# A change to a kernel

A Trainium2 kernel in raw Bass. Each change is traced through the code before it is run; then its result is given, and at the end why.

## The inputs

From the reference program:

~~~python
D_MODEL = 1024
BATCH = 1
SEQ = 512
DEPTH = 2
MEM_LEN = 256
HEAD_DIM = 64
DA_HEADS = 4
DA_V_DIM = 2 * HEAD_DIM
GQ_HEADS = 8
GQ_KV_HEADS = 2
GQ_REP = GQ_HEADS // GQ_KV_HEADS
MX_HEADS = 4
MX_HEAD_DIM = 128
BRANCH_W = 512
N_BRANCHES = 3
GRID_W = 64
ROPE_THETA = 10000.0
Q_BLOCK = 128
NORM_EPS = 1e-6
N_GROUPS = 4
EXPERTS_PER_GROUP = 8
N_EXPERTS = N_GROUPS * EXPERTS_PER_GROUP
TOP_K = 2
D_EXPERT = 512
MOE_BLOCK = 128
IN_WIDTHS = (DA_HEADS * 2 * HEAD_DIM,
             DA_HEADS * 2 * HEAD_DIM,
             DA_HEADS * DA_V_DIM,
             GQ_HEADS * HEAD_DIM,
             GQ_KV_HEADS * HEAD_DIM,
             GQ_KV_HEADS * HEAD_DIM,
             MX_HEADS * MX_HEAD_DIM,
             N_BRANCHES * D_MODEL)
D_IN = sum(IN_WIDTHS)
kernel_name = 'hybrid_diffattn_axialgqa_memxattn_hiermoe'
F32 = jnp.float32
_drawn_inputs = setup_inputs
def setup_inputs(seed: int = 0) -> dict:
    key = jax.random.key(seed)
    ks = jax.random.split(key, 32)
    def nrm(k, shape, scale):
        return jax.random.normal(k, shape, F32) * scale
    def gain(k, shape):
        return 1.0 + 0.02 * jax.random.normal(k, shape, F32)
    D = D_MODEL
    return {
        'x': nrm(ks[0], (BATCH, SEQ, D), 1.0),
        'mem': nrm(ks[1], (BATCH, MEM_LEN, D), 1.0),
        'mem_norm_g': gain(ks[2], (D,)),
        'w_mem_kv': nrm(ks[3], (D, 2 * MX_HEADS * MX_HEAD_DIM), D ** -0.5),
        'norm1_g': gain(ks[4], (DEPTH, D)),
        'w_in': nrm(ks[5], (DEPTH, D, D_IN), D ** -0.5),
        'lam_q1': nrm(ks[6], (DEPTH, HEAD_DIM), 0.1),
        'lam_k1': nrm(ks[7], (DEPTH, HEAD_DIM), 0.1),
        'lam_q2': nrm(ks[8], (DEPTH, HEAD_DIM), 0.1),
        'lam_k2': nrm(ks[9], (DEPTH, HEAD_DIM), 0.1),
        'subln_g': gain(ks[10], (DEPTH, DA_V_DIM)),
        'q_norm_g': gain(ks[11], (DEPTH, HEAD_DIM)),
        'k_norm_g': gain(ks[12], (DEPTH, HEAD_DIM)),
        'w_up_a': nrm(ks[13], (DEPTH, BRANCH_W, D), BRANCH_W ** -0.5),
        'w_up_b': nrm(ks[14], (DEPTH, BRANCH_W, D), BRANCH_W ** -0.5),
        'w_up_c': nrm(ks[15], (DEPTH, BRANCH_W, D), BRANCH_W ** -0.5),
        'w_out': nrm(ks[16], (DEPTH, D, D), D ** -0.5),
        'norm2_g': gain(ks[17], (DEPTH, D)),
        'w_router_group': nrm(ks[18], (DEPTH, D, N_GROUPS), D ** -0.5),
        'b_router_group': nrm(ks[19], (DEPTH, N_GROUPS), 0.01),
        'w_router_expert': nrm(ks[20], (DEPTH, D, N_EXPERTS), D ** -0.5),
        'b_router_expert': nrm(ks[21], (DEPTH, N_EXPERTS), 0.01),
        'w_exp_gate': nrm(ks[22], (DEPTH, N_EXPERTS, D, D_EXPERT), D ** -0.5),
        'w_exp_up': nrm(ks[23], (DEPTH, N_EXPERTS, D, D_EXPERT), D ** -0.5),
        'w_exp_down': nrm(ks[24], (DEPTH, N_EXPERTS, D_EXPERT, D), D_EXPERT ** -0.5),
        'final_norm_g': gain(ks[25], (D,)),
    }
def setup_inputs(seed=0):
    import zlib
    import numpy as np
    out = dict(_drawn_inputs(seed))
    spreads = {}
    factors = {'mem_norm_g': 4.774,
     'q_norm_g': 5.048,
     'k_norm_g': 5.954,
     'b_router_group': 4.12,
     'b_router_expert': 3.202,
     'final_norm_g': 7.845,
     'lam_q2': 4.334,
     'subln_g': 2.837}
    for name, (base, spread) in spreads.items():
        noise = np.random.default_rng([zlib.crc32(name.encode()), seed]).standard_normal(out[name].shape)
        drawn = base * np.exp(spread * noise) if base else spread * noise
        out[name] = __import__('jax').numpy.asarray(drawn.astype(out[name].dtype))
    for name, factor in factors.items():
        out[name] = (out[name] * factor).astype(out[name].dtype)
    return out
~~~

## The kernel

This version passes the check below. Parts that the changes do not touch are left out, as marked.

~~~python
import math
from contextlib import ExitStack
import numpy as np
import concourse.bass as bass
from concourse import mybir
F32 = mybir.dt.float32
F32R = mybir.dt.float32r
I32 = mybir.dt.int32
ALU = mybir.AluOpType
ACT = mybir.ActivationFunctionType
AX = mybir.AxisListType
P = 128
D = 1024
SEQ = 512
DEPTH = 2
MEM = 256
HD = 64
GRID_W = 64
EPS = 1e-6
NG, EPG = 4, 8
NE = NG * EPG
TOPK = 2
FE = 512
KT = D // P
TT = SEQ // P
SLOTS = SEQ * TOPK
CAP = 96
MAXOV = SLOTS // CAP
NSMALL = 13 * DEPTH + 9
QW = 256
NQ = SLOTS // QW
AQ, AK, AV, BQ, BK, BV, CQ, GL = 0, 512, 1024, 1536, 2048, 2176, 2304, 2816
RING = 6
MEM_SLOTS = (5, 4)
DENSE_PANELS = (
    ("in", AQ, 512, "dv", 8), ("in", AK, 512, "dv", 8), ("in", AV, 512, "da", 8),
# ... lines 37 to 43 left out
ND = len(DENSE_PANELS)
PANEL_AT = {n: j for j, n in enumerate(("aq", "ak", "av", "gate0", "", "up0", "bq", "bkv", "gate1", "", "up1",
                                        "cq", "gate2", "", "up2", "out0", "out1")) if n}
PER_DV = sum(n for *_, kind, n in DENSE_PANELS if kind == "dv")
PER_DA = sum(n for *_, kind, n in DENSE_PANELS if kind == "da")
FIRST_DA = 6
UPS_DV = [sum(p[4] for p in DENSE_PANELS[:PANEL_AT[f"up{br}"] + 1] if p[3] == "dv") for br in range(3)]
CW = 256
CHUNKS = [(j, c) for j, p in enumerate(DENSE_PANELS) for c in range(p[2] // CW)]
NC = len(CHUNKS)
def used_after(l, j, c=None):
    kind, n = DENSE_PANELS[j][3:]
    before = sum(p[4] for p in DENSE_PANELS[:j] if p[3] == kind)
    parts = max(DENSE_PANELS[j][2] // CW, 1)
    return kind, (PER_DV * l if kind == "dv" else FIRST_DA + PER_DA * l) + before + n * (parts if c is None else c + 1) // parts
DRING = 2
PARTS_SLOT, LOW_SLOT, GATE_SLOT = 2, 4, 5
EXPERT_SLOTS = ((5, 1, 0), (3, 2, 4))
OVER_SLOTS = (5, 3, 2)
def dense_slot(l, j):
    slot = j % DRING
    return slot, l * len(range(slot, ND, DRING)) + j // DRING + 1
ITEMS = [(br, j, t) for br in range(3) for j in (range(4) if br < 2 else range(2)) for t in range(TT)]
BRANCH_ITEMS = [[n for n, it in enumerate(ITEMS) if it[0] == br] for br in range(3)]
NI = len(ITEMS)
def build(nc, a, out):
    with ExitStack() as ctx:
        return _build(nc, ctx, a, out)
def _build(nc, ctx, a, out):
    def sem(name):
        return ctx.enter_context(nc.semaphore(name))
    def sb(name, shape, dt=F32):
        return ctx.enter_context(nc.sbuf_tensor(name, shape, dt))
    KB = 1024
# ... lines 78 to 82 left out
    ring = [nc.alloc_sbuf_tensor_at(f"ring{i}", [P, 4096], F32, offset=ring_base + i * 16 * KB) for i in range(RING)]
    xres = sb("xres", [P, TT, D])
# ... lines 85 to 95 left out
    gcols = sb("gcols", [P, 2 * DEPTH + 1, KT])
# ... lines 97 to 120 left out
    wts = sb("wts", [P, 2, TT])
    def at(name, shape, kb, dt=F32):
        size = 4 * int(np.prod(shape[1:]))
        assert kb * KB + size <= arena_kb * KB, name
        return nc.alloc_sbuf_tensor_at(name, shape, dt, offset=base + int(kb * KB))
# ... lines 126 to 136 left out
    wH = [nc.alloc_sbuf_tensor_at(f"wH{i}", [P, KT, CW], F32R, offset=ring_base + (PARTS_SLOT + i) * 16 * KB) for i in range(2)]
    wL = [nc.alloc_sbuf_tensor_at(f"wL{i}", [P, KT, CW], F32R, offset=ring_base + ((PARTS_SLOT + i) * 16 + 8) * KB) for i in range(2)]
# ... lines 139 to 162 left out
    gath = at("gath", [P, 2 * TT, D], 16)
# ... lines 164 to 182 left out
    bank = [ctx.enter_context(nc.psum_tensor(f"bank{i}", [P, 512], F32)) for i in range(8)]
    ybuf = nc.dram_tensor("ybuf", [SLOTS + CAP, D], F32, kind="Internal").ap()
    consts_in = sem("consts_in")
    x_in = sem("x_in")
    mem_in = sem("mem_in")
    ident_in = sem("ident_in")
    mem_gain_in = sem("mem_gain_in")
    const_made = sem("const_made")
    mem_w_in = [sem(f"mem_w_in{i}") for i in range(2)]
    loaded = [sem(f"loaded{i}") for i in range(DRING)]
    high_done = sem("high_done")
    split_done = sem("split_done")
    exp_loaded = [sem(f"exp_loaded{i}") for i in range(RING)]
    ss_done = sem("ss_done")
    std_done = sem("std_done")
    xn_ready = sem("xn_ready")
    nt_done = sem("nt_done")
    nt_out = sem("nt_out")
    dv_done = sem("dv_done")
    dv_free = sem("dv_free")
    da_done = sem("da_done")
    da_free = sem("da_free")
# ... lines 205 to 236 left out
    gate_done = sem("gate_done")
    silu_done = sem("silu_done")
    up_done = sem("up_done")
# ... lines 240 to 246 left out
    ov = [{n: sem(f"ov_{n}{l}") for n in ("l0", "l1", "l2", "gate", "silu", "up", "hid", "steps", "high", "split", "down", "yout", "store", "over")}
          for l in range(DEPTH)]
    y_all = sem("y_all")
    gathered = [sem(f"gathered{i}") for i in range(2 * TT)]
    combined = sem("combined")
    fin = sem("fin")
    out_sem = sem("out_sem")
    vs = sem("vs")
    asm = sem("asm")
    lam_d = sem("lam_d")
    lam_e = sem("lam_e")
    fing_in = sem("fing_in")
    fing = at("fing", [P, D], 48)
    yfin = at("yfin", [P, 2, D], 52)
    block = ctx.enter_context(nc.Block())
    def wait(eng, s, n):
        if not isinstance(n, int) or n > 0:
            eng.wait_ge(s, n)
    def used(l, j, c=None):
        kind, n = used_after(l, j, c)
        return (dv_done if kind == "dv" else da_done), n
    def panel_free(l, j):
        if DENSE_PANELS[j][0] == "up":
            return used(l, j)
        return split_done, NC * l + sum(q <= j for q, _ in CHUNKS)
    def slot_free(l, s):
        if s == GATE_SLOT:
            return dv_free, PER_DV * l + UPS_DV[2]
        if s == LOW_SLOT:
            return used(l, ND - 1)
        if s >= PARTS_SLOT:
            return used(l, *CHUNKS[max(n for n in range(NC) if n % 2 == s - PARTS_SLOT)])
        return panel_free(l, max(j for j in range(ND) if j % DRING == s))
    def wide(t, c):
        return t[:, 0:KT * c].rearrange("p (k c) -> p k c", k=KT)
    @block.sync
    def _(sp):
        def col(v, n):
            return v.rearrange("(k p) -> p k", p=P)
        def dense_load(l, j):
            kind, c0, width = DENSE_PANELS[j][:3]
            s, _ = dense_slot(l, j)
            if kind == "in":
                dst, src = wide(ring[s], width), a["w_in"][l, :, c0:c0 + width].rearrange("(k p) c -> p k c", p=P)
            elif kind == "out":
                dst, src = wide(ring[s], width), a["w_out"][l, :, c0:c0 + width].rearrange("(k p) c -> p k c", p=P)
            else:
                w = (a["w_up_a"], a["w_up_b"], a["w_up_c"])[c0]
                dst, src = ring[s][:].rearrange("p (k c) -> p k c", k=4), w[l].rearrange("(k p) c -> p k c", p=P)
            sp.dma_start(dst, src).then_inc(loaded[s], 16)
        sp.dma_start(memx[:], a["mem"].rearrange("b (t p) d -> p (b t) d", p=P)).then_inc(mem_in, 16)
        sp.dma_start(ident[:], a["ident"]).then_inc(ident_in, 16)
        sp.dma_start(gcols[:, 2 * DEPTH, :], col(a["mem_norm_g"], KT), allow_slow_non_contiguous=True).then_inc(mem_gain_in, 16)
        for n in range(2):
            sp.dma_start(wide(ring[MEM_SLOTS[n]], 512), a["w_mem_kv"][:, n * 512:(n + 1) * 512].rearrange(
                "(k p) c -> p k c", p=P)).then_inc(mem_w_in[n], 16)
        dense_load(0, 0)
        sp.dma_start(xres[:], a["x"].rearrange("b (t p) d -> p (b t) d", p=P)).then_inc(x_in, 16)
        small = []
        def load(dst, src):
            small.append(sp.dma_start(dst, src, allow_slow_non_contiguous=True).then_inc(consts_in, 16))
        for l in range(DEPTH):
            load(gcols[:, 2 * l, :], col(a["norm1_g"][l], KT))
# ... lines 310 to 329 left out
        dense_load(0, 1)
        def dense_loads(l, js):
            for j in js:
                if j >= DRING:
                    sp.wait_ge(*panel_free(l, j - DRING))
                else:
                    sp.wait_ge(down_split, 4 * (NE * l - 1))
                dense_load(l, j)
        for l in range(DEPTH):
            dense_loads(l, range(DRING, ND))
            def expert_loads(i):
                for b in range(2):
                    e = 2 * i + b
                    ei = slice(e, e + 1) if isinstance(e, int) else bass.ds(e, 1)
                    for k, w in enumerate((a["w_exp_gate"], a["w_exp_up"], a["w_exp_down"])):
                        s = EXPERT_SLOTS[b][k]
                        if isinstance(i, int):
                            sp.wait_ge(*slot_free(l, s))
                        else:
                            E = NE * l + e - 2
                            sp.wait_ge(*((gate_done, E + 1), (up_done, 2 * E + 2), (down_split, 4 * E + 4))[k])
                        sp.dma_start(ring[s][:].rearrange("p (k c) -> p k c", c=w.shape[3]),
                                     w[l, ei].rearrange("e (k p) c -> p (e k) c", p=P)).then_inc(exp_loaded[s], 16)
            expert_loads(0)
            with sp.Fori(1, NE // 2) as i:
                expert_loads(i)
            if l + 1 < DEPTH:
                dense_loads(l + 1, range(DRING))
            sp.wait_ge(up_done, 2 * NE * (l + 1))
            sp.wait_ge(tab_ready, l + 1)
            nov = sp.value_load(ovn[0:1, 0:1], min_val=0, max_val=MAXOV)
            with sp.If(nov > 0):
                with sp.Fori(0, nov) as i:
                    e = sp.value_load(ove[0:1, bass.ds(i, 1)], min_val=0, max_val=NE - 1)
                    for k, w in enumerate((a["w_exp_gate"], a["w_exp_up"], a["w_exp_down"])):
                        s = OVER_SLOTS[k]
                        o = ov[l]
                        sp.wait_ge(*((o["gate"], i + 1), (o["up"], 2 * i + 2), (o["down"], 4 * i + 4))[k])
                        sp.dma_start(ring[s][:].rearrange("p (k c) -> p k c", c=w.shape[3]),
                                     w[l, bass.ds(e, 1)].rearrange("e (k p) c -> p (e k) c", p=P)
                                     ).then_inc(ov[l][f"l{k}"], 16)
            sp.nop()
        for t in range(TT):
            sp.wait_ge(fin, t + 1)
            sp.dma_start(out[0, t * P:(t + 1) * P, :], yfin[:, t % 2, :]).then_inc(out_sem, 16)
            sp.wait_ge(out_sem, 16 * (t + 1))
    @block.gpsimd
    def _(pool):
        for l in range(DEPTH):
            if l:
                pool.wait_ge(ov[l - 1]["over"], 1)
            for n, (j, ch) in enumerate(CHUNKS):
                if n >= 2:
                    pool.wait_ge(*used(l, *CHUNKS[n - 2]))
                s, count = dense_slot(l, j)
                pool.wait_ge(loaded[s], 16 * count)
                w = wide(ring[s], DENSE_PANELS[j][2])[:, :, ch * CW:(ch + 1) * CW]
                pool.tensor_copy(wH[n % 2][:], w).then_inc(high_done, 1)
                pool.wait_ge(high_done, NC * l + n + 1)
                pool.tensor_tensor(wL[n % 2][:], w, wH[n % 2][:].bitcast(F32), ALU.subtract).then_inc(split_done, 1)
            pool.wait_ge(y_all, l + 1)
            for t in range(TT):
                for j in range(2):
                    pool.indirect_dma_start(
                        out=gath[:, 2 * t + j, :], out_offset=None, in_=ybuf[0:SLOTS, :],
                        in_offset=bass.IndirectOffsetOnAxis(ap=desti[:, j, t:t + 1], axis=0),
                    ).then_inc(gathered[2 * t + j], 16)
        pool.wait_ge(combined, DEPTH * TT)
        pool.dma_start(fing[:], a["final_norm_g"].rearrange("(o d) -> o d", o=1).broadcast_to([P, D])).then_inc(fing_in, 16)
    all_consts = 16 * NSMALL
    norm_tiles = {"mem": 0}
    for l in range(DEPTH):
        norm_tiles["n1", l] = 2 + 8 * l
        norm_tiles["n2", l] = 2 + 8 * l + 4
    norm_tiles["fin"] = 2 + 8 * DEPTH
    @block.tensor
    def _(pe):
        cnt_ = {"dv": 0, "da": 0, "tr": 0, "perm": 0, "chunk": 0}
        def chunk():
            n = cnt_["chunk"]
            cnt_["chunk"] += 1
            pe.wait_ge(split_done, n + 1)
            return wH[n % NC % 2], wL[n % NC % 2]
        def product(dst, lhs, rhs, k):
            (lH, lL), (rH, rL) = lhs, rhs
            pe.matmul(dst, lH, rH, start=(k == 0), stop=False)
            pe.matmul(dst, lH, rL, start=False, stop=False)
            return pe.matmul(dst, lL, rH, start=False, stop=(k == KT - 1))
        def dense(kind, lhs, rhs, n, cols):
            c = cnt_[kind]
            cnt_[kind] += 1
            done, free, b = (dv_done, dv_free, 0) if kind == "dv" else (da_done, da_free, 2)
            wait(pe, free, c - 1)
            for k in range(n):
                mm = pe.matmul(bank[b + c % 2][:, 0:cols], lhs(k), rhs(k), start=(k == 0), stop=(k == n - 1))
            return mm.then_inc(done, 1)
        def split_dense(kind, lhs, rhs, cols):
            c = cnt_[kind]
            cnt_[kind] += 1
            done, free, b = (dv_done, dv_free, 0) if kind == "dv" else (da_done, da_free, 2)
            wait(pe, free, c - 1)
            for k in range(KT):
                mm = product(bank[b + c % 2][:, 0:cols], lhs(k), rhs(k), k)
            mm.then_inc(done, 1)
        def norm_transposes(key, tiles):
            g0 = norm_tiles[key]
            for t in tiles:
                g = g0 + t
                pe.wait_ge(xn_ready, g + 1)
                wait(pe, nt_out, g - 1)
                for k in range(KT):
                    tr = pe.transpose(bank[4 + 2 * (g % 2) + k // 4][:, (k % 4) * P:(k % 4 + 1) * P],
                                      xn[:, g % 2, k * P:(k + 1) * P], ident[:])
                tr.then_inc(nt_done, 1)
        def head_transposes():
            r = cnt_["tr"]
            cnt_["tr"] += 1
            pe.wait_ge(rope_ready, r + 1)
            wait(pe, tr_out, r - 1)
            for k in range(2):
                tr = pe.transpose(bank[4 + r % 2][:, k * P:(k + 1) * P], roped[:, r % 2, k * P:(k + 1) * P], ident[:])
            tr.then_inc(tr_done, 1)
        def by_tokens(kind, chunks, between):
            for ch in range(chunks):
                H, L = chunk()
                for t in range(TT):
                    tok = slice(t * P, (t + 1) * P)
                    split_dense(kind, lambda k: (hH[:, k, tok], hL[:, k, tok]), lambda k: (H[:, k, :], L[:, k, :]), CW)
                    between(TT * ch + t)
        def by_features(groups):
            for f in range(groups):
                if f % 2 == 0:
                    H, L = chunk()
                cols = slice(f % 2 * P, (f % 2 + 1) * P)
                split_dense("da", lambda k: (H[:, k, cols], L[:, k, cols]), lambda k: (hH[:, k, :], hL[:, k, :]), 512)
        def attention(l, br):
# ... lines 466 to 481 left out
            def gate_part(q):
                for x in range(64 // len(items) * q, 64 // len(items) * (q + 1)):
                    f, k = x // KT, x % KT
                    if x % (2 * KT) == 0:
                        gate_w[0] = chunk()
                    if k == 0:
                        wait(pe, da_free, cnt_["da"] - 1)
                    H, L = (w[:, k, f % 2 * P:(f % 2 + 1) * P] for w in gate_w[0])
                    mm = product(bank[2 + cnt_["da"] % 2][:], (H, L), (hH[:, k, :], hL[:, k, :]), k)
                    if k == KT - 1:
                        mm.then_inc(da_done, 1)
                        cnt_["da"] += 1
            def turn(n):
                pe.wait_ge(p_ready, n + 1)
                wait(pe, pt_out, n)
                maps = 1 if br == 0 else 2
                nk = 4 if br < 2 else 2
                for m in range(maps):
                    for k in range(nk):
                        tr = pe.transpose(bank[4 + m][:, k * P:(k + 1) * P], prob[:, 2 * (n % 2) + m, k * P:(k + 1) * P], ident[:])
                tr.then_inc(pt_done, 1)
# ... lines 503 to 529 left out
        def ups(l, br):
            s, count = dense_slot(l, PANEL_AT[f"up{br}"])
            pe.wait_ge(loaded[s], 16 * count)
            up = ring[s][:].rearrange("p (k c) -> p k c", k=4)
            if br == 0:
                pe.wait_ge(sub_out, 4 * (l + 1))
            else:
                pe.wait_ge(o_out, l * NI + BRANCH_ITEMS[br][-1] + 1)
            for f in range(KT):
                dense("dv", lambda k: up[:, k, f * P:(f + 1) * P], lambda k: oT[:, k, :], 4, 512)
# ... lines 540 to 554 left out
        for l in range(DEPTH):
            n1 = norm_tiles["n1", l]
            norm_transposes(("n1", l), range(2))
            pe.wait_ge(nt_out, n1 + 1)
            def after_query(i):
                if i < 2:
                    norm_transposes(("n1", l), [i + 2])
                if i < 3:
                    pe.wait_ge(nt_out, n1 + i + 2)
                for _ in range((0, 0, 1, 2)[i] if i < 4 else 1):
                    head_transposes()
# ... lines 566 to 619 left out
            def expert(i, b):
                E = NE * l + b + 2 * i
                panels = EXPERT_SLOTS[b]
                s0 = pe.value_load(sidx[0:1, bass.ds(2 * i + b, 1)] if not isinstance(i, int) else sidx[0:1, b:b + 1],
                                   min_val=0, max_val=SLOTS)
                wg, wu = (ring[s] for s in panels[:2])
                one_expert(s0, wg, wu, b, [(exp_loaded[s], 16 * (NE // 2 * l + i + 1)) for s in panels[:2]],
                           silu_free=(silu_done, E - 1), hid_free=(hid_done, 2 * (E - 1)), hid_at=(hid_done, 2 * E),
                           y_free=(y_out, 2 * E), split_at=(down_split, 4 * E), done=(gate_done, up_done, down_done))
            def one_expert(s0, wg, wu, b, arrive, silu_free, hid_free, hid_at, y_free, split_at, done):
# ... lines 630 to 646 left out
                for f in range(4):
# ... lines 648 to 650 left out
                    H, L = dH[f % 3], dL[f % 3]
# ... lines 652 to 673 left out
            pe.sem_inc(o["over"], 1)
    @block.scalar
    def _(act):
        c = {"da": 0, "tr": 0}
        made = {}
        def own(s):
            made[s.name] = made.get(s.name, 0) + 1
            act.wait_ge(s, made[s.name])
        def squares(key, nt, src, ready):
            g0 = norm_tiles[key]
            for t in range(nt):
                ready(t)
                act.activation(junk[:], src(t), ACT.Square, accum_out=ss[:, t:t + 1]).then_inc(ss_done, 1)
                own(ss_done)
                act.activation(std[:, t:t + 1], ss[:, t:t + 1], ACT.Sqrt, scale=1.0 / D, bias=eps[:, 0:1]).then_inc(std_done, 1)
                own(std_done)
        def dense_out(dst, cols):
            n = c["da"]
            c["da"] += 1
            act.wait_ge(da_done, n + 1)
            act.activation(dst, bank[2 + n % 2][:, 0:cols], ACT.Copy).then_inc(da_free, 1)
            own(da_free)
        def heads_out(dst, tok):
            n = c["tr"]
            c["tr"] += 1
            act.wait_ge(tr_done, n + 1)
            act.activation(dst[:, :, tok], bank[4 + n % 2][:, 0:2 * P].rearrange("p (b t) -> p b t", b=2),
                           ACT.Copy).then_inc(tr_out, 1)
            own(tr_out)
# ... lines 703 to 719 left out
            def exps(n):
                for m in range(2):
                    act.wait_ge(bias_ready, 2 * n + m + 1)
                    wait(act, pt_done, n - 1)
                    act.activation(prob[:, 2 * (n % 2) + m, 0:cols], bank[m][:, 0:cols], ACT.Exp,
                                   bias=nbias[:, 2 * (n % 2) + m:2 * (n % 2) + m + 1], scale=scale,
                                   accum_out=rowsum[:, 2 * (n % 2) + m:2 * (n % 2) + m + 1]).then_inc(exp_done, 1)
                    own(exp_done)
            def turned(n):
                act.wait_ge(pt_done, n + 1)
                wait(act, pv_done, n)
                for m in range(maps_t):
                    ins = act.activation(pT[:, m, 0:nk, :], bank[4 + m][:, 0:nk * P].rearrange("p (k t) -> p k t", k=nk), ACT.Copy)
                ins.then_inc(pt_out, 1)
                own(pt_out)
# ... lines 735 to 749 left out
            def gate_out(f):
                g = c["da"]
                c["da"] += 1
                act.wait_ge(da_done, g + 1)
                if f == 0:
                    wait(act, dv_free, PER_DV * l + UPS_DV[br - 1] if br else 0)
                act.activation(gates_s[:, f, :], bank[2 + g % 2][:], ACT.Copy).then_inc(da_free, 1)
                own(da_free)
# ... lines 758 to 766 left out
        def sigmoids():
            for f in range(KT):
                act.activation(gates_s[:, f, :], gates_s[:, f, :], ACT.Sigmoid).then_inc(gate_ready, 1)
                own(gate_ready)
        for l in range(DEPTH):
            if l:
                squares(("n1", l), TT, lambda t: xres[:, t, :], lambda t: act.wait_ge(combined, (l - 1) * TT + t + 1))
            def turned_tile(i):
                h = i // TT % 2 * 2
                heads_out((qT if i < 2 * TT else kT)[:, h:h + 2], slice(i % TT * P, (i % TT + 1) * P))
# ... lines 777 to 785 left out
            for h in range(4):
                act.wait_ge(sub_turned, 4 * l + h + 1)
                act.activation(oT[:, h, :], bank[4 + h][:], ACT.Copy, scale=subg[:, l:l + 1]).then_inc(sub_out, 1)
                own(sub_out)
            sigmoids()
# ... lines 791 to 803 left out
            sigmoids()
            squares(("n2", l), TT, lambda t: xres[:, t, :], lambda t: act.wait_ge(dv_free, PER_DV * (l + 1) - TT + t + 1))
            act.wait_ge(nt_out, norm_tiles["n2", l] + TT)
            for t in range(TT):
                act.activation(xnH[:, t, :], xres[:, t, :], ACT.Copy, scale=rstd[:, t:t + 1]).then_inc(xn_high, 1)
                own(xn_high)
            act.wait_ge(gd_ready, 2 * l + 1)
# ... lines 811 to 815 left out
            for q in range(NQ):
                for k in range(KT):
                    g = (NQ * l + q) * KT + k
                    act.wait_ge(perm_done, g + 1)
                    act.activation(hsT[:, k, q * QW:(q + 1) * QW], bank[4 + g % 4][:, 0:QW], ACT.Copy,
                                   scale=gcols[:, 2 * l + 1, k:k + 1]).then_inc(perm_out, 1)
                    own(perm_out)
            act.wait_ge(starts_ready, l + 1)
            def window(b, s0, down_w, arrive, gate_at, hid_at, down_at, high, silu, y, store):
                wd = down_w[:].rearrange("p (k c) -> p k c", k=4)
                def high_part(f):
                    wait(act, down_at[0], down_at[1] + (0, -2, -1, 1)[f])
                    act.activation(dH[f % 3][:], wd[:, f, :], ACT.Copy).then_inc(high, 1)
                act.wait_ge(*arrive)
                for f in range(3):
                    high_part(f)
                act.wait_ge(*gate_at)
                wait(act, *hid_at)
                act.activation(gate_s[:, b], bank[b][:, 0:4 * CAP].rearrange("p (f c) -> p f c", f=4), ACT.Silu).then_inc(silu, 1)
                high_part(3)
                act.wait_ge(down_at[0], down_at[1] + 4)
                wait(act, *store)
                for h in range(2):
                    act.activation(ysb[0:CAP, h * 512:(h + 1) * 512], bank[4 + h][0:CAP, :], ACT.Copy).then_inc(y[0], 1)
                act.wait_ge(y[0], y[1] + 2)
                act.dma_start(ybuf[bass.ds(s0, CAP), :], ysb[0:CAP, :]).then_inc(store[0], 16)
            def expert(i, b):
                E = NE * l + 2 * i + b
                s0 = act.value_load(sidx[0:1, bass.ds(2 * i + b, 1)] if not isinstance(i, int) else sidx[0:1, b:b + 1],
                                    min_val=0, max_val=SLOTS)
                slot = EXPERT_SLOTS[b][2]
                window(b, s0, ring[slot], (exp_loaded[slot], 16 * (NE // 2 * l + i + 1)), (gate_done, E + 1),
                       (hid_done, 2 * (E - 1)), (down_done, 4 * E), down_high, silu_done, (y_out, 2 * E), (y_stored, 16 * E))
# ... lines 849 to 856 left out
            act.sem_inc(o["yout"], 2)
            nov = act.value_load(ovn[0:1, 0:1], min_val=0, max_val=MAXOV)
            with act.If(nov > 0):
                with act.Fori(0, nov) as i:
                    s0 = act.value_load(ovs[0:1, bass.ds(i, 1)], min_val=0, max_val=SLOTS)
                    window(0, s0, ring[OVER_SLOTS[2]], (o["l2"], 16 * i + 16), (o["gate"], i + 2), (o["hid"], 2 * i + 2),
                           (o["down"], 4 * i + 4), o["high"], o["silu"], (o["yout"], 2 * i + 2), (o["store"], 0))
                    act.wait_ge(o["store"], 16 * i + 16)
            act.sem_inc(y_all, 1)
        squares("fin", TT, lambda t: xres[:, t, :], lambda t: act.wait_ge(combined, (DEPTH - 1) * TT + t + 1))
    @block.vector
    def _(dve):
        c = {"dv": 0, "vs": 0, "rope": 0}
        made = {}
        def own(s):
            made[s.name] = made.get(s.name, 0) + 1
            dve.wait_ge(s, made[s.name])
        def v(ins):
            c["vs"] += 1
            ins.then_inc(vs, 1)
            dve.wait_ge(vs, c["vs"])
        def norm(key, nt, src, gcol, dst, ready=lambda t: None, between=lambda t: None):
            g0 = norm_tiles[key]
            def normalise(t):
                g = g0 + t
                ready(t)
                dve.wait_ge(std_done, g + 1)
                v(dve.reciprocal(rstd[:, t:t + 1], std[:, t:t + 1]))
                wait(dve, nt_done, g - 1)
                dve.tensor_scalar(xn[:, g % 2, :], src(t), rstd[:, t:t + 1], None, ALU.mult).then_inc(xn_ready, 1)
                own(xn_ready)
            def columns(t):
                g = g0 + t
                dve.wait_ge(nt_done, g + 1)
                for h in range(2):
                    ins = dve.tensor_tensor(dst[:, 4 * h:4 * h + 4, t * P:(t + 1) * P],
                                            bank[4 + 2 * (g % 2) + h][:].rearrange("p (k t) -> p k t", k=4),
                                            gcol[:, 4 * h:4 * h + 4].unsqueeze(2).broadcast_to([P, 4, P]), ALU.mult)
                ins.then_inc(nt_out, 1)
                own(nt_out)
            def split_columns(t):
                g = g0 + t
                tok = slice(t * P, (t + 1) * P)
                dve.wait_ge(nt_done, g + 1)
                for h in range(2):
                    ins = dve.tensor_tensor(scaledT[:, g % 2, 4 * h:4 * h + 4, :],
                                            bank[4 + 2 * (g % 2) + h][:].rearrange("p (k t) -> p k t", k=4),
                                            gcol[:, 4 * h:4 * h + 4].unsqueeze(2).broadcast_to([P, 4, P]), ALU.mult)
                v(ins)
                v(dve.tensor_copy(hH[:, :, tok], scaledT[:, g % 2]))
                dve.tensor_tensor(hL[:, :, tok], scaledT[:, g % 2], hH[:, :, tok].bitcast(F32),
                                  ALU.subtract).then_inc(nt_out, 1)
                own(nt_out)
            normalise(0)
            for t in range(nt):
                if t + 1 < nt:
                    normalise(t + 1)
                if dst is None:
                    split_columns(t)
                else:
                    columns(t)
                if t >= 2:
                    between(t - 2)
        def take_dense():
            n = c["dv"]
            c["dv"] += 1
            dve.wait_ge(dv_done, n + 1)
            return bank[n % 2]
        def rotate(x, cos, sin, nh, dst, free):
            xv = x.rearrange("p (h a c) -> p h a c", a=2, c=32)
            dv = dst.rearrange("p (h a c) -> p h a c", a=2, c=32)
            tv = tmp[:, 0:nh * HD].rearrange("p (h a c) -> p h a c", a=2, c=32)
            dve.tensor_tensor(dv, xv, cos, ALU.mult)
            dve.tensor_tensor(tv[:, :, 0], xv[:, :, 1], sin[:, 0].unsqueeze(1).broadcast_to([P, nh, 32]), ALU.mult)
            ins = dve.tensor_tensor(tv[:, :, 1], xv[:, :, 0], sin[:, 1].unsqueeze(1).broadcast_to([P, nh, 32]), ALU.mult)
            if free:
                ins.then_inc(dv_free, 1)
                own(dv_free)
            else:
                v(ins)
            return dve.tensor_tensor(dst, dst, tmp[:, 0:nh * HD], ALU.add)
# ... lines 938 to 945 left out
        for l in range(DEPTH):
            lv = lamv[:, 4 * l:4 * l + 4, :].rearrange("p (a b) c -> p a b c", b=2)
            v(dve.tensor_tensor(lv[:, :, 0], lv[:, :, 0], lv[:, :, 1], ALU.mult))
            dve.tensor_reduce(lamd[:, 2 * l:2 * l + 2], lv[:, :, 0], AX.X, ALU.add).then_inc(lam_d, 1)
            own(lam_d)
        def lambdas():
            dve.wait_ge(lam_e, 1)
            for l in range(DEPTH):
                v(dve.tensor_tensor(lam[:, l:l + 1], lamd[:, 2 * l:2 * l + 1], lamd[:, 2 * l + 1:2 * l + 2], ALU.subtract))
                v(dve.tensor_tensor(lam[:, l:l + 1], lam[:, l:l + 1], laminit[:, l, 0:1], ALU.add))
                v(dve.tensor_tensor(subg[:, l:l + 1], subg[:, l:l + 1], laminit[:, l, 1:2], ALU.mult))
        def attention(l, br):
# ... lines 958 to 960 left out
            def maxima(n):
                for m in range(2):
                    q = 2 * (n % 2) + m
                    dve.wait_ge(s_done, 2 * n + m + 1)
                    wait(dve, exp_done, 2 * n + m - 3)
                    v(dve.tensor_reduce(mx[:, q:q + 1], bank[m][:, 0:cols], AX.X, ALU.max))
                    dve.tensor_scalar(nbias[:, q:q + 1], mx[:, q:q + 1], -scale, None, ALU.mult).then_inc(bias_ready, 1)
                    own(bias_ready)
            def normalise(n):
                q = 2 * (n % 2)
                dve.wait_ge(exp_done, 2 * n + 2)
                v(dve.reciprocal(rsum[:, q:q + 2], rowsum[:, q:q + 2]))
                p0, p1 = prob[:, q, 0:cols], prob[:, q + 1, 0:cols]
                if br == 0:
                    v(dve.tensor_scalar(p1, p1, rsum[:, q + 1:q + 2], lam[:, l:l + 1], ALU.mult, ALU.mult))
                    ins = dve.scalar_tensor_tensor(out=p0, in0=p0, scalar=rsum[:, q:q + 1], in1=p1, op0=ALU.mult, op1=ALU.subtract)
                else:
                    dve.tensor_scalar(p0, p0, rsum[:, q:q + 1], None, ALU.mult)
                    ins = dve.tensor_scalar(p1, p1, rsum[:, q + 1:q + 2], None, ALU.mult)
                ins.then_inc(p_ready, 1)
                own(p_ready)
            for n in items:
                maxima(n)
                normalise(n)
        def gates(l, br):
            for f in range(KT):
                b = take_dense()
                dve.wait_ge(gate_ready, 24 * l + 8 * br + f + 1)
                to = mergedT[:, f, :] if br == 0 else tmp[:]
                mf = mergedT[:, f, :]
                dve.tensor_tensor(to, gates_s[:, f, :], b[:], ALU.mult).then_inc(dv_free, 1)
                own(dv_free)
                if br:
                    v(dve.tensor_tensor(mf, mf, tmp[:], ALU.add))
                if br == 2:
                    v(dve.tensor_copy(hH[:, f, :], mf))
                    dve.tensor_tensor(hL[:, f, :], mf, hH[:, f, :].bitcast(F32), ALU.subtract).then_inc(merged, 1)
                    own(merged)
        for l in range(DEPTH):
            def rope_a(i):
                t = i % TT
                b = take_dense()
                r = c["rope"]
                c["rope"] += 1
                wait(dve, tr_done, r - 1)
                rotate(b[:, 0:CW], cosA[:, t].unsqueeze(1).unsqueeze(1).broadcast_to([P, 4, 2, 32]), sinA[:, t], 4,
                       roped[:, r % 2, :], True).then_inc(rope_ready, 1)
                own(rope_ready)
            norm(("n1", l), TT, lambda t: xres[:, t, :], gcols[:, 2 * l, :], None, between=rope_a)
            for i in range(2, 4 * TT):
                rope_a(i)
            if l == 0:
                lambdas()
            attention(l, 0)
            dve.wait_ge(sq_root, l + 1)
            v(dve.reciprocal(hsq[:], hsq[:]))
            for h in range(4):
                oh = o_tok[:, TT * h:TT * h + TT, :]
# ... lines 1019 to 1029 left out
            for i in range(3 * TT):
# ... lines 1031 to 1040 left out
                v(dve.tensor_tensor(tmp[:, 0:w], raw[:, 0:w], raw[:, 0:w], ALU.mult))
                dve.tensor_reduce(hss[:, 0:nh], tmp[:, 0:w].rearrange("p (h c) -> p h c", c=HD), AX.X, ALU.add).then_inc(hss_done, 1)
                own(hss_done)
                dve.wait_ge(hstd_done, 3 * TT * l + i + 1)
# ... lines 1045 to 1062 left out
            def add_out(n, t):
                b = take_dense()
                xs = xres[:, t, n * CW:(n + 1) * CW]
                dve.tensor_tensor(xs, xs, b[:, 0:CW], ALU.add).then_inc(dv_free, 1)
                own(dv_free)
            for n in range(3):
# ... lines 1069 to 1079 left out
            def argmax(vals, width, m, sel, cnd):
                v(dve.tensor_reduce(m, vals, AX.X, ALU.max))
                v(dve.tensor_tensor(cnd, vals, m.unsqueeze(2).broadcast_to([P, TT, width]), ALU.is_equal))
                v(dve.tensor_tensor(cnd, cnd, first[:, 0:width].unsqueeze(1).broadcast_to([P, TT, width]), ALU.mult))
                v(dve.tensor_reduce(ex[:], cnd, AX.X, ALU.max))
                v(dve.tensor_tensor(sel, cnd, ex[:].unsqueeze(2).broadcast_to([P, TT, width]), ALU.is_equal))
            lgg = lg[:, :, 0:NG]
            argmax(lgg, NG, m1[:], gsel[:], gt[:])
            dve.tensor_tensor(gt[:], lgg, m1[:].unsqueeze(2).broadcast_to([P, TT, NG]), ALU.subtract).then_inc(gd_ready, 1)
            own(gd_ready)
            v(dve.tensor_scalar(gsel[:], gsel[:], 1.0, 1e30, ALU.subtract, ALU.mult))
# ... lines 1091 to 1096 left out
            argmax(em[:], NE, m2[:], sel2[:], cand[:])
            dve.tensor_tensor(cand[:], sel1[:], sel2[:], ALU.add).then_inc(sel_ready, 1)
            own(sel_ready)
            dve.wait_ge(gexp_done, 2 * l + 1)
            dve.tensor_tensor(m2[:], m2[:], m1[:], ALU.subtract).then_inc(gd_ready, 1)
            own(gd_ready)
            v(dve.tensor_reduce(gp[:], gt[:], AX.X, ALU.add))
            v(dve.reciprocal(gp[:], gp[:]))
            for t in range(TT):
                dve.wait_ge(xn_high, TT * l + t + 1)
                ins = dve.scalar_tensor_tensor(out=xnL[:, t, :], in0=xres[:, t, :], scalar=rstd[:, t:t + 1],
                                               in1=xnH[:, t, :].bitcast(F32), op0=ALU.mult, op1=ALU.subtract)
            ins.then_inc(split_ready, 1)
            own(split_ready)
            dve.wait_ge(gexp_done, 2 * l + 2)
# ... lines 1112 to 1123 left out
            for q in range(NQ):
# ... lines 1125 to 1130 left out
                for t in range(TT):
                    ins = dve.scalar_tensor_tensor(out=pick[:, q % 2, t, :], in0=iota[:], scalar=desth[:, 1, t:t + 1],
                                                   in1=pick[:, q % 2, t, :].bitcast(F32),
                                                   op0=ALU.is_equal, op1=ALU.add)
                ins.then_inc(pick_ready, 1)
                own(pick_ready)
                if q == 1:
# ... lines 1138 to 1153 left out
            def per_e(x):
                return x.unsqueeze(1).broadcast_to(full)
# ... lines 1156 to 1173 left out
            def window(b, down_w, high_at, split, down_at, silu_at, up_at, hid_sem, made_at):
                wd = down_w[:].rearrange("p (k c) -> p k c", k=4)
                def low_part(f):
                    dve.wait_ge(high_at[0], high_at[1] + f + 1)
                    wait(dve, down_at[0], down_at[1] + (0, -2, -1, 1)[f])
                    dve.tensor_tensor(dL[f % 3][:], wd[:, f, :], dH[f % 3][:].bitcast(F32), ALU.subtract).then_inc(split, 1)
                for f in range(3):
                    low_part(f)
                dve.wait_ge(*silu_at)
                for h in range(2):
                    fs = slice(2 * h, 2 * h + 2)
                    dve.wait_ge(up_at[0], up_at[1] + h + 1)
                    dve.tensor_tensor(gate_s[:, b, fs, :], gate_s[:, b, fs, :],
                                      bank[2 + 4 * b + h][:, 0:2 * CAP].rearrange("p (f c) -> p f c", f=2),
                                      ALU.mult).then_inc(hid_whole, 1)
                    dve.wait_ge(hid_whole, made_at + 2 * h + 1)
                    dve.tensor_copy(hidH[:, b, fs, :], gate_s[:, b, fs, :]).then_inc(hid_whole, 1)
                    dve.wait_ge(hid_whole, made_at + 2 * h + 2)
                    dve.tensor_tensor(hidL[:, b, fs, :], gate_s[:, b, fs, :], hidH[:, b, fs, :].bitcast(F32),
                                      ALU.subtract).then_inc(hid_sem, 1)
                low_part(3)
            def expert(i, b):
                E = NE * l + 2 * i + b
                window(b, ring[EXPERT_SLOTS[b][2]], (down_high, 4 * E), down_split, (down_done, 4 * E),
                       (silu_done, E + 1), (up_done, 2 * E), hid_done, 4 * E)
# ... lines 1199 to 1204 left out
            o = ov[l]
            hid_whole = o["steps"]
            dve.sem_inc(o["hid"], 2)
            nov = dve.value_load(ovn[0:1, 0:1], min_val=0, max_val=MAXOV)
            with dve.If(nov > 0):
                with dve.Fori(0, nov) as i:
                    window(0, ring[OVER_SLOTS[2]], (o["high"], 4 * i), o["split"], (o["down"], 4 * i + 4),
                           (o["silu"], i + 1), (o["up"], 2 * i + 2), o["hid"], 4 * i)
            dve.nop()
            for t in range(TT):
                for j in range(2):
                    dve.wait_ge(gathered[2 * t + j], 16 * (l + 1))
                    ins = dve.scalar_tensor_tensor(out=xres[:, t, :], in0=gath[:, 2 * t + j, :], scalar=wts[:, j, t:t + 1],
                                                   in1=xres[:, t, :], op0=ALU.mult, op1=ALU.add)
                    if j == 0:
                        v(ins)
                ins.then_inc(combined, 1)
                own(combined)
        dve.wait_ge(fing_in, 16)
        for t in range(TT):
            dve.wait_ge(std_done, norm_tiles["fin"] + t + 1)
            v(dve.reciprocal(rstd[:, t:t + 1], std[:, t:t + 1]))
            wait(dve, out_sem, 16 * (t - 1))
            dve.scalar_tensor_tensor(out=yfin[:, t % 2, :], in0=xres[:, t, :], scalar=rstd[:, t:t + 1], in1=fing[:],
                                     op0=ALU.mult, op1=ALU.mult).then_inc(fin, 1)
            own(fin)
_INS = ("x", "mem", "mem_norm_g", "w_mem_kv", "norm1_g", "w_in", "lam_q1", "lam_k1", "lam_q2", "lam_k2",
        "subln_g", "q_norm_g", "k_norm_g", "w_up_a", "w_up_b", "w_up_c", "w_out", "norm2_g",
        "w_router_group", "b_router_group", "w_router_expert", "b_router_expert",
        "w_exp_gate", "w_exp_up", "w_exp_down", "final_norm_g")
# ... lines 1235 to 1252 left out
def kernel(**inputs):
# ... lines 1254 to 1258 left out
    for name, arr in given.items():
        arrays[f"in_{name}"] = arr
        aps[name] = nc.dram_tensor(f"in_{name}", arr.shape, mybir.dt.from_np(arr.dtype), kind="ExternalInput").ap()
    result = nc.dram_tensor("result", (1, SEQ, D), F32, kind="ExternalOutput").ap()
# ... lines 1263 to 1266 left out
~~~

## The check

Each version is built for the chip and then run in the instruction-level simulator with its race detector on. The run must end, and the outputs must be finite and agree with the reference within bounds. A version can fail by a data race, a semaphore race, a deadlock, NaN or inf, wrong values, a read of memory that it has not written, or a refusal by the build. The simulator fills memory that was never written with NaN and refuses most reads of bytes that still belong to an earlier tile.

## Change 1, to the kernel above

~~~diff
--- before.py
+++ after.py
@@ -24,7 +24,7 @@
 KT = D // P
 TT = SEQ // P
 SLOTS = SEQ * TOPK
-CAP = 96
+CAP = 84
 MAXOV = SLOTS // CAP
 NSMALL = 13 * DEPTH + 9
 QW = 256
@@ -192,6 +192,8 @@
     loaded = [sem(f"loaded{i}") for i in range(DRING)]
     high_done = sem("high_done")
     split_done = sem("split_done")
+    first_high = sem("first_high")
+    first_split = sem("first_split")
     exp_loaded = [sem(f"exp_loaded{i}") for i in range(RING)]
     ss_done = sem("ss_done")
     std_done = sem("std_done")
@@ -265,10 +267,16 @@
     def used(l, j, c=None):
         kind, n = used_after(l, j, c)
         return (dv_done if kind == "dv" else da_done), n
+    def split_at(l, n):
+        return (first_split, 2 * (l - 1) + n + 1) if l and n < 2 else (split_done, NC * l - 2 * l + n + 1)
+    def chunk_of(l, n):
+        j, ch = CHUNKS[n]
+        s, count = dense_slot(l, j)
+        return wide(ring[s], DENSE_PANELS[j][2])[:, :, ch * CW:(ch + 1) * CW], (loaded[s], 16 * count)
     def panel_free(l, j):
         if DENSE_PANELS[j][0] == "up":
             return used(l, j)
-        return split_done, NC * l + sum(q <= j for q, _ in CHUNKS)
+        return split_at(l, sum(q <= j for q, _ in CHUNKS) - 1)
     def slot_free(l, s):
         if s == GATE_SLOT:
             return dv_free, PER_DV * l + UPS_DV[2]
@@ -353,9 +361,6 @@
             expert_loads(0)
             with sp.Fori(1, NE // 2) as i:
                 expert_loads(i)
-            if l + 1 < DEPTH:
-                dense_loads(l + 1, range(DRING))
-            sp.wait_ge(up_done, 2 * NE * (l + 1))
             sp.wait_ge(tab_ready, l + 1)
             nov = sp.value_load(ovn[0:1, 0:1], min_val=0, max_val=MAXOV)
             with sp.If(nov > 0):
@@ -364,11 +369,14 @@
                     for k, w in enumerate((a["w_exp_gate"], a["w_exp_up"], a["w_exp_down"])):
                         s = OVER_SLOTS[k]
                         o = ov[l]
+                        sp.wait_ge(*((gate_done, NE * (l + 1) - 1), (gate_done, NE * (l + 1)), (up_done, 2 * NE * (l + 1)))[k])
                         sp.wait_ge(*((o["gate"], i + 1), (o["up"], 2 * i + 2), (o["down"], 4 * i + 4))[k])
                         sp.dma_start(ring[s][:].rearrange("p (k c) -> p k c", c=w.shape[3]),
                                      w[l, bass.ds(e, 1)].rearrange("e (k p) c -> p (e k) c", p=P)
                                      ).then_inc(ov[l][f"l{k}"], 16)
             sp.nop()
+            if l + 1 < DEPTH:
+                dense_loads(l + 1, range(DRING))
         for t in range(TT):
             sp.wait_ge(fin, t + 1)
             sp.dma_start(out[0, t * P:(t + 1) * P, :], yfin[:, t % 2, :]).then_inc(out_sem, 16)
@@ -376,16 +384,13 @@
     @block.gpsimd
     def _(pool):
         for l in range(DEPTH):
-            if l:
-                pool.wait_ge(ov[l - 1]["over"], 1)
-            for n, (j, ch) in enumerate(CHUNKS):
+            for n in range(2 if l else 0, NC):
                 if n >= 2:
                     pool.wait_ge(*used(l, *CHUNKS[n - 2]))
-                s, count = dense_slot(l, j)
-                pool.wait_ge(loaded[s], 16 * count)
-                w = wide(ring[s], DENSE_PANELS[j][2])[:, :, ch * CW:(ch + 1) * CW]
+                w, arrived = chunk_of(l, n)
+                pool.wait_ge(*arrived)
                 pool.tensor_copy(wH[n % 2][:], w).then_inc(high_done, 1)
-                pool.wait_ge(high_done, NC * l + n + 1)
+                pool.wait_ge(high_done, split_at(l, n)[1])
                 pool.tensor_tensor(wL[n % 2][:], w, wH[n % 2][:].bitcast(F32), ALU.subtract).then_inc(split_done, 1)
             pool.wait_ge(y_all, l + 1)
             for t in range(TT):
@@ -394,7 +399,6 @@
                         out=gath[:, 2 * t + j, :], out_offset=None, in_=ybuf[0:SLOTS, :],
                         in_offset=bass.IndirectOffsetOnAxis(ap=desti[:, j, t:t + 1], axis=0),
                     ).then_inc(gathered[2 * t + j], 16)
-        pool.wait_ge(combined, DEPTH * TT)
         pool.dma_start(fing[:], a["final_norm_g"].rearrange("(o d) -> o d", o=1).broadcast_to([P, D])).then_inc(fing_in, 16)
     all_consts = 16 * NSMALL
     norm_tiles = {"mem": 0}
@@ -408,7 +412,7 @@
         def chunk():
             n = cnt_["chunk"]
             cnt_["chunk"] += 1
-            pe.wait_ge(split_done, n + 1)
+            pe.wait_ge(*split_at(n // NC, n % NC))
             return wH[n % NC % 2], wL[n % NC % 2]
         def product(dst, lhs, rhs, k):
             (lH, lL), (rH, rL) = lhs, rhs
@@ -863,6 +867,12 @@
                            (o["down"], 4 * i + 4), o["high"], o["silu"], (o["yout"], 2 * i + 2), (o["store"], 0))
                     act.wait_ge(o["store"], 16 * i + 16)
             act.sem_inc(y_all, 1)
+            if l + 1 < DEPTH:
+                act.wait_ge(o["over"], 1)
+                for n in range(2):
+                    w, arrived = chunk_of(l + 1, n)
+                    act.wait_ge(*arrived)
+                    act.activation(wH[n][:], w, ACT.Copy).then_inc(first_high, 1)
         squares("fin", TT, lambda t: xres[:, t, :], lambda t: act.wait_ge(combined, (DEPTH - 1) * TT + t + 1))
     @block.vector
     def _(dve):
@@ -982,6 +992,18 @@
             for n in items:
                 maxima(n)
                 normalise(n)
+        def combine(l, t):
+            for j in range(2):
+                dve.wait_ge(gathered[2 * t + j], 16 * (l + 1))
+                ins = dve.scalar_tensor_tensor(out=xres[:, t, :], in0=gath[:, 2 * t + j, :], scalar=wts[:, j, t:t + 1],
+                                               in1=xres[:, t, :], op0=ALU.mult, op1=ALU.add)
+                if j == 0:
+                    v(ins)
+            ins.then_inc(combined, 1)
+            own(combined)
+        def combine_ahead(l, t):
+            for u in ([0, 1], [2], [3], [])[t]:
+                combine(l, u)
         def gates(l, br):
             for f in range(KT):
                 b = take_dense()
@@ -1006,7 +1028,8 @@
                 rotate(b[:, 0:CW], cosA[:, t].unsqueeze(1).unsqueeze(1).broadcast_to([P, 4, 2, 32]), sinA[:, t], 4,
                        roped[:, r % 2, :], True).then_inc(rope_ready, 1)
                 own(rope_ready)
-            norm(("n1", l), TT, lambda t: xres[:, t, :], gcols[:, 2 * l, :], None, between=rope_a)
+            norm(("n1", l), TT, lambda t: xres[:, t, :], gcols[:, 2 * l, :], None,
+                 ready=(lambda t: combine_ahead(l - 1, t)) if l else lambda t: None, between=rope_a)
             for i in range(2, 4 * TT):
                 rope_a(i)
             if l == 0:
@@ -1211,17 +1234,15 @@
                     window(0, ring[OVER_SLOTS[2]], (o["high"], 4 * i), o["split"], (o["down"], 4 * i + 4),
                            (o["silu"], i + 1), (o["up"], 2 * i + 2), o["hid"], 4 * i)
             dve.nop()
-            for t in range(TT):
-                for j in range(2):
-                    dve.wait_ge(gathered[2 * t + j], 16 * (l + 1))
-                    ins = dve.scalar_tensor_tensor(out=xres[:, t, :], in0=gath[:, 2 * t + j, :], scalar=wts[:, j, t:t + 1],
-                                                   in1=xres[:, t, :], op0=ALU.mult, op1=ALU.add)
-                    if j == 0:
-                        v(ins)
-                ins.then_inc(combined, 1)
-                own(combined)
-        dve.wait_ge(fing_in, 16)
+            if l + 1 < DEPTH:
+                for n in range(2):
+                    w, _ = chunk_of(l + 1, n)
+                    dve.wait_ge(first_high, 2 * l + n + 1)
+                    dve.tensor_tensor(wL[n][:], w, wH[n][:].bitcast(F32), ALU.subtract).then_inc(first_split, 1)
         for t in range(TT):
+            combine_ahead(DEPTH - 1, t)
+            if t == 0:
+                dve.wait_ge(fing_in, 16)
             dve.wait_ge(std_done, norm_tiles["fin"] + t + 1)
             v(dve.reciprocal(rstd[:, t:t + 1], std[:, t:t + 1]))
             wait(dve, out_sem, 16 * (t - 1))
~~~

### Trace

1. The diff in order.
   - `CAP` goes from 96 to 84, so `MAXOV` goes from 10 to 12.
   - New semaphores `first_high` and `first_split`, new helpers `split_at` and `chunk_of`; `panel_free` is rewritten.
   - Sync: the next layer's first two dense loads move after the overflow loop; the `up_done` wait becomes one wait per overflow slot.
   - Pool: layer 1 starts at chunk 2, the `over` wait goes, `high_done` is renumbered, and the `combined` wait before `fing` goes.
   - PE `chunk()` uses `split_at`.
   - ACT and DVE write chunks 0 and 1 of layer 1 into `wH`/`wL`.
   - DVE: the combine moves into the next norm's `ready`, or into the final loop.

2. CAP. Does each window still fit? The gate bank holds 4*84=336 fp32 and an up bank 168, both below 512. `ysb[0:84]` starts at partition 0, and `ybuf` has 1024+84 rows for a start of at most 1024. The overflow count is at most the sum of floor((count-1)/84), which is at most floor(1024/84)=12=`MAXOV`. The table construction and the matmul operands of `one_expert` are partly left out and are not guessed at. Nothing printed hard-codes 96.

3. Numbering of `split_at`. Layer 0 gives `split_done` n+1, up to NC. In layer 1, chunks 0 and 1 give `first_split` 1 and 2. Chunk 2 gives NC-2+3=NC+1, which is Pool's next increment after the NC of layer 0. The last, n=NC-1, gives 2*NC-2, equal to the total of NC+(NC-2). Pool's `high_done` skips the same two, so `split_at(l, n)[1]` is right there too. `panel_free(1, 0)` covers chunks 0 and 1 and gives `first_split` 2; `panel_free(1, 1)` gives chunk 3, NC+2. PE's `n // NC, n % NC` agrees. The counts hold.

4. Who has finished with the bytes of `wH`/`wL` when ACT and DVE write them? They sit in ring slots 2 and 3. Those last held expert 31's up and gate weights, or overflow down and up weights. ACT waits for `down_done` of every window and then `o["over"]`. Down products follow the up and gate products in PE order, and the PSUM page of the Trainium skill states that matmuls complete in program order. Suspicion: `pe.sem_inc(o["over"], 1)` is a sequencer instruction and may fire early. ACT's own wait `act.wait_ge(down_at[0], down_at[1] + 4)` on the last window already covers completion, and DVE's low part of the same weights precedes that product through the split wait. So the bytes are free.

5. Source of the copy. `chunk_of(1, 0)` is panel 0 in slot 0, with count 9+0+1=10, so `loaded[0]` must reach 160. Layer 0 loads slot 0 nine times (j=0,2,..,16), so only the new load meets it. Sync issues that load after `down_split` 4*(32-1)=124, which is expert 30's fourth part; slot 0 is that expert's down panel and expert 31 uses slot 4. Slot 1 holds expert 30's up panel, whose products DVE awaited before that fourth part. DVE reads the same source without its own `loaded` wait, but `first_high` follows ACT's wait, so the order is transitive.

6. Increments and legality. `first_high` has one producer, ACT, strict FIFO; `first_split` has one, DVE. ACT Copy into F32R is the form `dH` uses, and the subtraction has two SBUF inputs starting at partition 0. Pool's chunk 2 write of `wH[0]` waits for `used(1, 0, 0)`, so PE has read both parts by then, and chunk 3 waits likewise.

7. Is there a cycle at the layer change? ACT needs `over` and the load. Sync's load needs the overflow loop and `down_split`. DVE needs `first_high`, Pool's gathers need `y_all`, which ACT raises before its new wait. PE needs `xn_ready`, which needs the combine, after DVE's two subtractions. No arrow returns to sync or ACT, so all proceed.

8. Removed `up_done` wait on sync. Overflow slot 5 was last read by expert 30's gate: `gate_done` 31 for l=0. Slot 3 was read by expert 31's gate: 32. Slot 2 was read by expert 31's up: `up_done` 64. These are exactly the three new values. With `nov` zero no overflow load is issued and the dense loads carry their own wait.

9. Combine in layer 1. `normalise(0)` runs combine 0 and 1 (`combined` 1, 2), `normalise(1)` runs 2, `normalise(2)` runs 3, `normalise(3)` none. ACT's `squares` for tile t waits for `combined` t+1, always produced before DVE waits for that `std_done`. Each tile is combined once; `gathered` is awaited at 16*(l+1).

10. Does a norm write land on `gath` before it is read? `gath` covers 16 to 48 KB of the arena, two 4 KB rows per tile. `split_columns(0)` runs after combine 0, 1 and 2, with only 40 to 48 KB still unread; `split_columns(1)`, the ropes and all attention come after combine 3. Early writers are `xn` for tiles 0 and 1, `scaledT`, `hH` and `hL` for tile 0, and ACT's `junk`. Their placements are in lines left out, so an overlap with 40 to 48 KB cannot be shown or excluded. This is the main uncertainty.

11. `fing`. It is at 48 KB and `gath` ends at 16*1024+8*4096=49152, exactly 48 KB, so the gathers do not touch it. The load now follows `y_all` 2, after every layer 1 expert's down product, with hidden parts and weights consumed before it. Combine reads only `gath`, `wts` and `xres`. The load therefore does not need `combined`.

12. Final loop. t=0 combines tiles 0 and 1 (`combined` 5, 6), then waits for `fing_in` 16 and `std_done`; t=1 combines 7, t=2 combines 8. ACT's `squares` waits for 5, 6, 7, 8, so nothing stalls. `yfin` from 52 KB is written after `combined` and is guarded by `out_sem`.

13. Weighing. No printed line yields a race, a wrong count or a cycle. The riskiest new access whose lines are visible is the ACT write into `wH` in slots 2 and 3, closed by ACT's last `down_at` wait and `o["over"]`. What remains is an arena overlap in step 10, and overflow windows becoming more frequent with `CAP` 84. The forecast is a pass.

Verdict before the run: it passes the check (chance of passing: 75 in 100).

### Result

The version passed the check.

## Why change 1 passed

A near version deadlocked:

~~~text
DeadlockException: Deadlock detected!
simulate(): machine quiescent with 10 timeline(s) still parked — deadlock:
  Core 0: DVE waits for PL, PL waits for PE, PE waits for DVE.
  The program has branches, so an instruction said to be still to come may never run.
  Core 0: DVE is stuck at I-14267 (TensorScalarPtr, kernel.py:1233): gathered0 (Sem200) is 16 and must be >= 32. PL I-770 (DMACopy, kernel.py:398) would add 16, but comes 76 instructions after I-643, where PL is stuck.
[cut]
~~~

From that version to this one:

~~~diff
--- before.py
+++ after.py
@@ -259,5 +259,5 @@
     lam_e = sem("lam_e")
     fing_in = sem("fing_in")
-    fing = at("fing", [P, D], 72)
+    fing = at("fing", [P, D], 48)
     yfin = at("yfin", [P, 2, D], 52)
     block = ctx.enter_context(nc.Block())
@@ -993,4 +993,16 @@
                 maxima(n)
                 normalise(n)
+        def combine(l, t):
+            for j in range(2):
+                dve.wait_ge(gathered[2 * t + j], 16 * (l + 1))
+                ins = dve.scalar_tensor_tensor(out=xres[:, t, :], in0=gath[:, 2 * t + j, :], scalar=wts[:, j, t:t + 1],
+                                               in1=xres[:, t, :], op0=ALU.mult, op1=ALU.add)
+                if j == 0:
+                    v(ins)
+            ins.then_inc(combined, 1)
+            own(combined)
+        def combine_ahead(l, t):
+            for u in ([0, 1], [2], [3], [])[t]:
+                combine(l, u)
         def gates(l, br):
             for f in range(KT):
@@ -1018,5 +1030,5 @@
                 own(rope_ready)
             norm(("n1", l), TT, lambda t: xres[:, t, :], gcols[:, 2 * l, :], None,
-                 ready=combine_ahead if l else lambda t: None, between=rope_a)
+                 ready=(lambda t: combine_ahead(l - 1, t)) if l else lambda t: None, between=rope_a)
             for i in range(2, 4 * TT):
                 rope_a(i)
@@ -1228,18 +1240,6 @@
                     dve.wait_ge(first_high, 2 * l + n + 1)
                     dve.tensor_tensor(wL[n][:], w, wH[n][:].bitcast(F32), ALU.subtract).then_inc(first_split, 1)
-            def combine(t):
-                for j in range(2):
-                    dve.wait_ge(gathered[2 * t + j], 16 * (l + 1))
-                    ins = dve.scalar_tensor_tensor(out=xres[:, t, :], in0=gath[:, 2 * t + j, :], scalar=wts[:, j, t:t + 1],
-                                                   in1=xres[:, t, :], op0=ALU.mult, op1=ALU.add)
-                    if j == 0:
-                        v(ins)
-                ins.then_inc(combined, 1)
-                own(combined)
-            def combine_ahead(t):
-                for u in ([0, 1], [2], [3], [])[t]:
-                    combine(u)
         for t in range(TT):
-            combine_ahead(t)
+            combine_ahead(DEPTH - 1, t)
             if t == 0:
                 dve.wait_ge(fing_in, 16)
~~~

The likeliest break was the layer number used by the moved combine. `combine` waits with `dve.wait_ge(gathered[2 * t + j], 16 * (l + 1))`. Layer 0's gathers raise each `gathered` semaphore once, to 16. Layer 1's norm must consume those gathers, so it needs l=0. This version ensures that: `combine(l, t)` takes the layer as an argument, and the norm passes `combine_ahead(l - 1, t)`, giving 16*(0+1)=16.

The near version defined `combine(t)` inside `for l in range(DEPTH)` and read the enclosing `l`. A Python closure reads that variable when called, and layer 1's norm calls it with l already 1. The wait became 16*(1+1)=32. The message shows exactly that: `gathered0 (Sem200) is 16 and must be >= 32`. The missing 16 comes from I-770, 76 instructions after I-643, where Pool is stuck on PE. Likely I-643 is a chunk wait on `used(l, ...)`. PE in turn needs DVE's `xn_ready`, so the three-way cycle closes.

In the final loop `l` stays 1 after the loop, so the near closure was right there; this version passes `DEPTH - 1`. The original kernel combined inside iteration `l`, before `l` advanced. The deciding rule is Python scoping plus the semaphore count, from the code and the message.

The trace in hindsight. Step 9 decided it, but thinly: it records "`gathered` is awaited at 16*(l+1)" without substituting the passed layer, l-1=0, so 16. That substitution is where the near version broke.

Step 7 is false in "No arrow returns to sync or ACT": ACT's layer 1 `squares` waits for DVE's `combined`, and sync's `panel_free(1, 0)` waits for DVE's `first_split` 2. Both waits come after the work DVE needs to raise `combined` and `first_split`, so no cycle forms.

Steps 2, 10 and 11 rest partly on left-out table, `one_expert` and arena lines. The pass settles, for the simulated run, that no overlap with `gath` or `fing` was caught and that `CAP` 84 gave accepted values; it does not settle the chip, which was not run.

To carry over. When a layer's tail is moved into the next layer's iteration, substitute the actual layer number into every semaphore threshold, and check whether a nested function takes it as an argument or reads a loop variable that has since advanced.
